# A change to a kernel

A Trainium2 kernel in raw Bass. Each change is traced through the code before it is run; then its result is given, and at the end why.

## The inputs

From the reference program:

~~~python
D_MODEL = 1024
BATCH = 1
SEQ = 256
DEPTH = 2
GRID_W = 64
CTX_LEN = 256
N_MIXERS = 4
ALPHA = (2 * DEPTH) ** 0.25
BETA = (8 * DEPTH) ** -0.25
LN_EPS = 1e-5
RMS_EPS = 1e-6
NEG_INF = -1e30
ROPE_THETA = 10000.0
Q_BLOCK = 128
F32 = jnp.float32
HGRN_HEADS = 8
HGRN_DK = D_MODEL // HGRN_HEADS
HGRN_DV = D_MODEL // HGRN_HEADS
GLA_CHUNK = 64
SWA_Q_HEADS = 16
SWA_KV_HEADS = 4
SWA_HEAD_DIM = D_MODEL // SWA_Q_HEADS
SWA_WINDOW = 128
NA_HEADS = 16
NA_HEAD_DIM = D_MODEL // NA_HEADS
NA_WIN_ROWS = 8
NA_WIN_COLS = 16
GQA_Q_HEADS = 8
GQA_KV_HEADS = 2
GQA_HEAD_DIM = D_MODEL // GQA_Q_HEADS
PEER_HEADS = 8
PEER_NKEYS = 128
PEER_N = PEER_NKEYS * PEER_NKEYS
PEER_DQ = 256
PEER_TOPK = 16
PEER_CHUNK = 128
kernel_name = 'hybrid_diffusion_hgrn2_swa_natten_gqa_peer'
_drawn_inputs = setup_inputs
def setup_inputs(seed: int = 0) -> dict:
    key = jax.random.key(seed)
    ks = iter(jax.random.split(key, 32))
    nrm = lambda shape, scale: jax.random.normal(next(ks), shape, F32) * scale
    occ = [len(range(m, DEPTH, N_MIXERS)) for m in range(N_MIXERS)]
    d = D_MODEL
    out_scale = d ** -0.5 * BETA
    return {
        'x': nrm((BATCH, SEQ, d), 1.0),
        'c': nrm((BATCH, d), 1.0),
        'ctx': nrm((BATCH, CTX_LEN, d), 1.0),
        'c_ctx': nrm((d,), 1.0),
        'mod_w': nrm((DEPTH, d, 6 * d), d ** -0.5),
        'mod_b': nrm((DEPTH, 6 * d), 0.02),
        'ln_g': 1.0 + nrm((DEPTH, 2, d), 0.02),
        'ln_b': nrm((DEPTH, 2, d), 0.02),
        'peer_wq': nrm((DEPTH, d, PEER_HEADS * PEER_DQ), d ** -0.5),
        'peer_keys': nrm((DEPTH, PEER_HEADS, 2, PEER_NKEYS, PEER_DQ // 2), (PEER_DQ // 2) ** -0.5),
        'peer_u': nrm((DEPTH, PEER_N, d), d ** -0.5),
        'peer_v': nrm((DEPTH, PEER_N, d), BETA),
        'hgrn_w_in': nrm((occ[0], d, 5 * d), d ** -0.5),
        'hgrn_lb_logits': nrm((DEPTH + 1, HGRN_HEADS * HGRN_DK), 0.1),
        'hgrn_norm_g': 1.0 + nrm((occ[0], HGRN_DV), 0.02),
        'hgrn_w_out': nrm((occ[0], d, d), out_scale),
        'swa_w_in': nrm((occ[1], d, (SWA_Q_HEADS + 2 * SWA_KV_HEADS) * SWA_HEAD_DIM), d ** -0.5),
        'swa_sink': nrm((occ[1], SWA_Q_HEADS), 0.1),
        'swa_w_out': nrm((occ[1], SWA_Q_HEADS * SWA_HEAD_DIM, d), out_scale),
        'na_w_in': nrm((occ[2], d, 3 * NA_HEADS * NA_HEAD_DIM), d ** -0.5),
        'na_rpb': nrm((occ[2], NA_HEADS, 2 * NA_WIN_ROWS - 1, 2 * NA_WIN_COLS - 1), 0.02),
        'na_w_out': nrm((occ[2], NA_HEADS * NA_HEAD_DIM, d), out_scale),
        'gqa_w_in': nrm((occ[3], d, (GQA_Q_HEADS + 2 * GQA_KV_HEADS) * GQA_HEAD_DIM), d ** -0.5),
        'gqa_q_norm': 1.0 + nrm((occ[3], GQA_HEAD_DIM), 0.02),
        'gqa_k_norm': 1.0 + nrm((occ[3], GQA_HEAD_DIM), 0.02),
        'gqa_w_out': nrm((occ[3], GQA_Q_HEADS * GQA_HEAD_DIM, d), out_scale),
    }
def setup_inputs(seed=0):
    import zlib
    import numpy as np
    out = dict(_drawn_inputs(seed))
    spreads = {}
    factors = {'hgrn_lb_logits': 7.898, 'hgrn_norm_g': 3.844, 'swa_sink': 64.0}
    for name, (base, spread) in spreads.items():
        noise = np.random.default_rng([zlib.crc32(name.encode()), seed]).standard_normal(out[name].shape)
        drawn = base * np.exp(spread * noise) if base else spread * noise
        out[name] = __import__('jax').numpy.asarray(drawn.astype(out[name].dtype))
    for name, factor in factors.items():
        out[name] = (out[name] * factor).astype(out[name].dtype)
    return out
~~~

## The kernel

This version passes the check below. Parts that the changes do not touch are left out, as marked.

~~~python
from contextlib import ExitStack
import numpy as np
import concourse.bass as bass
from concourse import mybir
F32 = mybir.dt.float32
F32R = mybir.dt.float32r
U32 = mybir.dt.uint32
U8 = mybir.dt.uint8
ALU = mybir.AluOpType
ACT = mybir.ActivationFunctionType
AX = mybir.AxisListType
P = 128
D = 1024
KT = D // P
SEQ = 256
CTX = 256
TOK = SEQ + CTX
NB = TOK // P
DEPTH = 2
# ... lines 20 to 24 left out
CHUNKS = 6
# ... lines 26 to 31 left out
RING_G = 4
# ... lines 33 to 40 left out
ACT_T = 3
NK = 128
# ... lines 43 to 47 left out
C_ID, C_IOTA, C_ONE, C_ROT, C_COS, C_SIN, C_MASK = 0, 128, 256, 384, 512, 768, 1024
# ... lines 49 to 51 left out
        self.eng, self.sem, self.base, self.k = eng, sem, 0, 0
# ... lines 53 to 57 left out
    def link(self, ins):
        self.did(ins)
        self.wait()
    def enter(self, i, per):
        self.start = self.base + self.k
        self.base, self.k, self.per = self.start + i * per, 0, per
    def leave(self, n):
        assert self.k == self.per, (self.k, self.per)
        self.base, self.k = self.start + n * self.per, 0
def build(nc, a):
    ctx = ExitStack()
    with ctx:
        def sem(name):
            return ctx.enter_context(nc.semaphore(name))
# ... lines 72 to 79 left out
        modcol = sb("modcol", [P, DEPTH, 96])
        small = sb("small", [P, 160])
# ... lines 82 to 86 left out
        h_hi, h_lo = h_parts[:, 0, :, :], h_parts[:, 1, :, :]
        p_hi = sb("p_hi", [P, 2, ND_MAX], F32R)
        p_lo = sb("p_lo", [P, 2, ND_MAX], F32R)
        banks = [ctx.enter_context(nc.psum_tensor(f"bank{i}", [P, 512], F32)) for i in range(8)]
# ... lines 91 to 96 left out
        ident = const[:, C_ID:C_ID + P]
        iota = const[:, C_IOTA:C_IOTA + P]
        mean_w = const[:, C_ONE:C_ONE + P]
        W = [0, WSLOT]
        A_HT = 2 * WSLOT
# ... lines 102 to 112 left out
        hT = ar(A_HT, 4096, k=KT, t=TOK)
        oT = ar(A_OT, 4096, k=KT, t=TOK)
        xtok = ar(W[1], 4096, b=NB, d=D)
        A_LN = A_HD + 2048
        ln_x = ar(A_LN, 4096, b=NB, d=D)
        ln_t = ar(A_LN + 4096, 4096, s=4, d=D)
        ln_m = ar(A_LN + 8192, 2048, s=2, d=D)
        ln_g = ar(A_LN + 10240, 1024)
        ln_b = ar(A_LN + 11264, 1024)
        cond = small[:, 0:16].rearrange("p (s k) -> p s k", s=2)
        lb = small[:, 16:24]
        omlb = small[:, 24:32]
        ng = small[:, 32:33]
        lgt = small[:, 33:57].rearrange("p (r h) -> p r h", r=3)
        sink = small[:, 57:73]
        stat = small[:, 73:153]
        neg_half = small[:, 153:154]
# ... lines 130 to 144 left out
        wm_b = sem("mod_sums")
        modT_a = sem("mod_rows_turned")
# ... lines 147 to 150 left out
        mod_c = sem("mod_columns")
        x_in = sem("x_loaded")
        xT_pe = sem("x_transposed")
        hT_done = sem("hT_ready")
        hT_h = sem("hT_high")
# ... lines 156 to 178 left out
        rbc = sem("head_scales_spread")
# ... lines 180 to 186 stand in the diff
        ln_o = sem("ln_finished")
        x_out = sem("x_stored")
        x1T = sem("tokens_transposed")
        h1 = sem("tokens_modulated")
        hh = sem("tokens_high_part")
        hl = sem("tokens_low_part")
# ... lines 193 to 205 left out
        ch_t = sem("choices_transposed")
# ... lines 207 to 213 stand in the diff
        gin_in = [sem(f"gates_loaded{i}") for i in range(2)]
# ... lines 215 to 232 left out
        y_ac = [sem(f"expert_outputs{i}") for i in range(2)]
        qk_pe = sem("swa_projected")
        qk_sb = sem("swa_copied")
# ... lines 236 to 248 left out
        B_HF = 2 * WSLOT
# ... lines 250 to 255 left out
        hf = ar(B_HF, 4096, k=KT, t=TOK)
# ... lines 257 to 280 left out
        oh_j = ar(6144, 2048, s=2, d=D)
# ... lines 282 to 286 left out
        y_tok = ar(B_HF + 5120, 1024)
# ... lines 288 to 291 left out
        WOUT_ORDER = [[(0, 1), (1, 1), (0, 0), (1, 0), (2, 0), (3, 0), (2, 1), (3, 1)], [(0, 1), (0, 0), (1, 0), (1, 1)]]
        Y_BLOCK = [[max(k for k, x in enumerate(o) if x[0] == b) + 1 for b in range(len(o) // 2)] for o in WOUT_ORDER]
# ... lines 294 to 299 left out
        def wt(slot):
            return ar(W[slot], KT * WCOLS, k=KT, n=WCOLS)
        def wh(slot):
            return ar(W[slot], WSLOT, k=KT, n=HCOLS)
        ORDER = ([("head", i) for i in range(HEADS)]
# ... lines 305 to 308 left out
        def tiles8(buf, slot):
            return buf[:, slot, :].rearrange("p (t j) -> p t j", t=8)
# ... lines 311 to 321 left out
        wm = ar(A_HT + 2 * D, 2 * D, s=2, d=D)
# ... lines 323 to 330 stand in the diff
        modT = arena[0:32, A_KC + 512:A_KC + 512 + 2 * P].rearrange("p (s d) -> p s d", s=2)
        def mcol(layer, s, chunk, k):
            n = 2 * (chunk * KT + k) + s
            return modcol[:, layer, n:n + 1]
        def hd(slot, off, n):
            return arena[:, A_HD + slot * HD + off:A_HD + slot * HD + off + n]
        O_Q, O_QD, O_KD, O_C, O_G, O_V, O_AT = 0, 512, 1536, 2560, 4608, 5120, 5632
# ... lines 338 to 350 left out
        CHAIN = FW + BW
# ... lines 352 to 357 left out
        rawq = ar(A_C1 + 1024, 1024, s=2, t=512)
# ... lines 359 to 371 left out
        BLOCKS = [[0, 1, 2, 3], [2, 3]]
        DENSE = [[1, 2, 3], [2, 3]]
        STREAMS = [[0, 1], [1]]
        TS = [slice(0, TOK), slice(256, TOK)]
        DS = [slice(P, TOK), slice(256, TOK)]
        ND = [384, 256]
        H1_BASE = [0, 16]
        PS_BASE = [0, 16]
# ... lines 380 to 385 stand in the diff
        GROUPS = NK // 8
# ... lines 387 to 397 left out
        def _(sp):
            def tile(name, i):
                k = RING[(name, i)]
                s = k % 2
                was, at = ORDER[k - 2]
# ... lines 403 to 448 left out
            def ln_rows(layer, which, streams, base, blocks, src):
                chunk = 2 if which == 0 else 5
                at = (layer * CHUNKS + chunk) * D
                sp.wait_ge(ln_o, base)
# ... lines 453 to 459 stand in the diff
                for i in range(2):
                    tile(["wq0", "wq1"][p], i)
                sp.dma_start(kp.rearrange("p m n -> p (m n)"), a["keys"][p]).then_inc(keys_in, 16)
            def mod_block(i, ring):
                sp.wait_ge(wm_b, i + 1)
                sp.dma_start(ring[:, i % 2, :], a["wm"][i]).then_inc(wm_in[i % 2], 16)
            def x_of(b):
                return a["ctx"][0, b * P:b * P + P, :] if b < 2 else a["x"][0, (b - 2) * P:(b - 1) * P, :]
# ... lines 468 to 474 stand in the diff
                tile(names, 3)
                sp.wait_ge(qw_l, 16 * (p + 1))
                N0, K0, nB = p * PAIRS, KA[p], KA[p] // 8
                def load(name, j, raw, q, done):
                    sp.dma_start(raw[:, q, :], a[name][p, j]).then_inc(done[q], 16)
# ... lines 480 to 507 left out
                at = (CHUNKS + [2, 5][p]) * D
# ... lines 509 to 554 left out
                def ln_row(i):
                    at = CHUNKS * D * p + 5 * D
                    if i < 2:
                        sp.dma_start(ln_m[:, i, :], modd[i, at:at + D].partition_broadcast(P)).then_inc(ln_min, 16)
                    elif i == 2:
                        sp.dma_start(ln_g, a["ln_g"][p, 1].partition_broadcast(P)).then_inc(ln_in, 16)
                    elif i == 3:
                        sp.dma_start(ln_b, a["ln_b"][p, 1].partition_broadcast(P)).then_inc(ln_in, 16)
                    elif i < 6:
                        sp.dma_start(cb_e[:, i - 4, :], cs[i - 4, :].partition_broadcast(P)).then_inc(cb_in, 16)
                def experts_and_row(j, q, N):
                    experts(j, q, N)
# ... lines 567 to 572 stand in the diff
                        group(n, experts)
                    with sp.Fori(8, GROUPS - 1) as n:
# ... lines 575 to 581 stand in the diff
                    if j == NK - 5:
                        sp.wait_ge(p_do[1], 1 + N0 + PAIRS - 4)
                        gates(NK // 4 - 1, 1)
# ... lines 585 to 587 left out
                if p == 0:
# ... lines 589 to 607 stand in the diff
            for i in range(M_WOUT + 2, M_LOOP):
                mod_block(i, wm)
            peer_first(0)
# ... lines 611 to 617 stand in the diff
            peer_first(1)
            peer(1)
            sp.wait_ge(x_out, 32)
        @block.tensor
        def _(pe):
            mm = nc.tensor.matmul
# ... lines 624 to 640 left out
            for i in range(FIRST):
# ... lines 642 to 645 left out
                for k in range(KT):
                    last = mm(banks[i % 2][0:2, :], cond[:, :, k], w[:, k, :], start=(k == 0), stop=(k == KT - 1))
                last.then_inc(mod_pe, 1)
# ... lines 649 to 664 stand in the diff
                    pe.wait_ge(hw_l, 5 * g + (c + 1))
                out = banks[c][:, :]
                for k in range(4 * half, 4 * half + 4):
                    for i, (w, x) in enumerate(((w_hi, h_hi[:, k, :]), (w_hi, h_lo[:, k, :]), (w_lo, h_hi[:, k, :]))):
# ... lines 669 to 770 left out
            pe.wait_ge(mod_c, 2)
# ... lines 772 to 774 left out
            for h in range(HEADS):
                pe.wait_ge(rdiag, h + 1)
                mm(banks[h % 4][:, :], mean_w, rmsdiag(h), start=True, stop=True).then_inc(rbc, 1)
# ... lines 778 to 794 stand in the diff
# ... lines 795 to 797 left out
# ... lines 798 to 803 stand in the diff
# ... lines 804 to 816 left out
                for g in range(16):
                    query_unit(g)
# ... lines 819 to 825 stand in the diff
# ... lines 826 to 855 left out
                with pe.Fori(0, ND[p] // 16) as n:
# ... lines 857 to 867 stand in the diff
                    pe.wait_ge(p_l[q], 1 + N + 1)
                    pe.wait_ge(v_l[q], 1 + N + 1)
                    for b in range(nd):
                        for half in range(2):
# ... lines 872 to 888 left out
                for j in range(NK - 7, NK):
                    if j + 1 < NK:
# ... lines 891 to 898 stand in the diff
                for m in range(4):
# ... lines 900 to 905 stand in the diff
                    pe.wait_ge(qk_sb, n_qk + 1)
                    if n_qk == 0:
                        pe.wait_ge(swa_c, 16)
                    mm(banks[2 + n_qk % 2][:, 0:SEQ], rot, rawq[:, n_qk % 2, 0:SEQ], start=True, stop=True).then_inc(rot_pe, 1)
                    n_qk += 1
            w = arrived("qkv", 2)
            for m in range(2):
                pe.wait_ge(rope, n_qk - 1)
                for k in range(KT):
                    last = mm(banks[n_qk % 2][:, :], wt(w)[:, k, m * P:(m + 1) * P], hT[:, k, :], start=(k == 0), stop=(k == KT - 1))
                last.then_inc(qk_pe, 1)
                pe.wait_ge(qk_sb, n_qk + 1)
                mm(banks[2 + n_qk % 2][:, 0:SEQ], rot, rawq[:, n_qk % 2, CTX:TOK], start=True, stop=True).then_inc(rot_pe, 1)
                n_qk += 1
            for b in range(NB):
                for k in range(KT):
                    last = mm(banks[4 + b // 2][:, (b % 2) * 256:(b % 2 + 1) * 256], hT[:, k, b * P:(b + 1) * P], wt(w)[:, k, 256:512],
# ... lines 923 to 925 left out
            def att_scores(i):
                kv, b = ATT[i // 4]
                j, half, bank = 4 * (kv // 2) + i % 4, kv % 2, banks[i % 4]
                cols = slice(b * P, (b + 1) * P)
# ... lines 930 to 969 left out
        def _(act):
            af_ = nc.scalar.activation
            in_hand(act, ON_ACT)
            act.wait_ge(setup_t, 1)
            af_(cond.rearrange("p s k -> p (s k)"), banks[2][:, 0:16], ACT.Sigmoid).then_inc(setup_a, 1)
# ... lines 975 to 994 stand in the diff
            def sigmoid(g, slot, c):
                off = (O_Q, coff(0) + TOK, coff(0), O_G)[c]
                act.wait_ge(proj, 4 * g + c + 1)
                af_(hd(slot, off, TOK), banks[c][:, :], ACT.Sigmoid).then_inc(sig, 1)
            def values(g, slot, n):
                act.wait_ge(vproj, 2 * g + n)
                af_(hd(slot, O_V, TOK), banks[7][:, :], ACT.Copy).then_inc(vsb, 1)
# ... lines 1002 to 1051 left out
            def peer(p):
                blocks, nd = BLOCKS[p], len(DENSE[p])
                def high_w(g):
                    if g >= 16:
                        return
                    i, m = g // 4, g % 4
                    k = RING[(["wq0", "wq1"][p], i)]
                    if m == 0:
                        act.wait_ge(w_loaded[k % 2], 16 * (k // 2 + 1))
# ... lines 1061 to 1078 stand in the diff
                        high_w(g + 4)
                        act.wait_ge(qw_pe, 16 * p + g + 1)
                        if i or p:
                            act.wait_ge(ps_pe, PS_BASE[p] + len(blocks) * i)
                        af_(qp[:, m, TS[p]], banks[QB[m]][:, TS[p]], ACT.Copy).then_inc(pq_sb, 1)
                    for n, b in enumerate(blocks):
                        act.wait_ge(ps_pe, PS_BASE[p] + len(blocks) * i + n + 1)
                        af_(sc[:, b, 4 * i:4 * i + 4, :].rearrange("p m n -> p (m n)"), banks[4 + n % 2][:, :], ACT.Copy).then_inc(ps_sb, 1)
# ... lines 1087 to 1121 left out
                for n in range(nd):
                    act.wait_ge(ch_t, CH_BASE[p] + n + 1)
                    ins = af_(ijw[:, :, n * P:(n + 1) * P], banks[6 + n % 2][:, 0:3 * P].rearrange("p (c t) -> p c t", c=3), ACT.Copy)
                    ins.then_inc(ch_sb, 1)
                def weigh(q, n):
                    act.wait_ge(coleq[q], n + G_BASE[p] + 1)
                    for t in range(ACT_T):
# ... lines 1129 to 1135 stand in the diff
                        act.wait_ge(g_out[c], 1 + 16 * (SPILLED[p][c] + k))
                    for half in range(2):
                        act.wait_ge(g_pe[q], 1 + 2 * (n + G_BASE[p]) + half + 1)
                        t0 = 16 * (at % 2) + 8 * q + 4 * half
                        dst = gb[:, c, :, t0:t0 + 4, :].rearrange("p j t f -> p t j f")
                        af_(dst, banks[2 * q + half][:, :].rearrange("p (t j f) -> p t j f", t=4, f=4), ACT.Copy).then_inc(g_sb[q], 1)
# ... lines 1142 to 1172 left out
                for j in range(K0):
                    raw, done = (v_raw, v_in) if j % 4 < 2 else (u_raw, u_in)
                    step(j % 2, j // 2 + N0, (j + 1) % 2, (j + 1) // 2 + N0, j + 1 >= K0, False, raw, done, N0 + K0 // 4 + j // 4)
                step(0, K0 // 2 + N0, 1, K0 // 2 + N0, more=K0 > 0)
                if p == 0:
# ... lines 1178 to 1180 left out
                    af_(p_tok, s_tok, ACT.Gelu_apprx_tanh).then_inc(dots_a, 1)
# ... lines 1182 to 1185 left out
                        steps8(n)
# ... lines 1187 to 1193 stand in the diff
                    act.wait_ge(rope, i - 1)
                n = SEQ if i < 8 else TOK
                af_(rawq[:, i % 2, 0:n], banks[i % 2][:, 0:n], ACT.Copy).then_inc(qk_sb, 1)
            act.wait_ge(qk_pe, 14)
            for i in range(2):
                ins = af_(v1[:, 2 * i:2 * i + 2, :].rearrange("p b c -> p (b c)"), banks[4 + i][:, :], ACT.Copy)
            ins.then_inc(qk_sb, 1)
            def exponentials(i):
                G, x = i // 4, i % 4
                st = stat[:, (G % 2) * 20:(G % 2) * 20 + 20]
# ... lines 1204 to 1225 left out
        def _(dve):
# ... lines 1227 to 1335 left out
            def states(h, slot):
# ... lines 1337 to 1339 left out
                for d in range(2):
                    dve.wait_ge(ds, 1 + 2 * h + d + 1)
                    for i in range(3):
# ... lines 1343 to 1345 left out
                        else:
                            ins = V.scalar_tensor_tensor(STr[:, 3 * d + i, :], STr[:, 3 * d + i - 1, :], decay(d, CHAIN[3 * d + i]), src, ALU.mult, ALU.add)
# ... lines 1348 to 1384 left out
            for h in range(HEADS):
                if h >= 2:
                    dve.wait_ge(rbc, h - 1)
                V.tensor_tensor(rmsdiag(h).rearrange("p (b t) -> p b t", b=NB), ident.unsqueeze(1).broadcast_to([P, NB, P]),
                                stat[:, h * NB:(h + 1) * NB].unsqueeze(2).broadcast_to([P, NB, P]), ALU.mult).then_inc(rdiag, 1)
                if h:
                    dve.wait_ge(rbc, h)
# ... lines 1392 to 1398 stand in the diff
                    if y_need:
                        dve.wait_ge(y_pe, y_need[i])
                    for half in range(2):
# ... lines 1402 to 1408 stand in the diff
                        did(V.bn_stats(st[:, 6 * half:6 * half + 6], ln_x[:, b, 512 * half:512 * half + 512]))
                    st_.wait()
                    link(V.bn_aggr(st[:, 12:14], st[:, 0:12]))
                    link(V.tensor_scalar(st[:, 15:16], st[:, 12:13], -1.0, None, ALU.mult))
                    V.tensor_scalar(st[:, 13:14], st[:, 13:14], LN_EPS, None, ALU.add).then_inc(ln_v, 1)
                def back(i, b):
# ... lines 1415 to 1434 stand in the diff
                          lambda v, i, x: V.match_replace(x, v[:, 0:8], x, LOWEST),
                          lambda v, i, x: V.max(v[:, 8:16], x),
                          lambda v, i, x: V.max_index(i[:, 8:16], v[:, 8:16], x))
                for stage in stages:
# ... lines 1439 to 1452 stand in the diff
                    dve.wait_ge(wm_b, 2 + M_LOOP)
                    m = modcol[:, 1, 2 * KT:4 * KT]
                    V.tensor_scalar(m, m, 1.0, None, ALU.add).then_inc(mod_c, 1)
# ... lines 1456 to 1628 left out
                    dve.wait_ge(p_cols, 8)
# ... lines 1630 to 1636 stand in the diff
                        elif j + 1 in TAIL_M:
# ... lines 1638 to 1644 stand in the diff
                    dve.wait_ge(wm_b, 2 + M_ALL)
# ... lines 1646 to 1655 stand in the diff
            link(V.tensor_copy(ident_r, ident))
# ... lines 1657 to 1678 left out
            def maxima(G):
                kv = ATT[G][0]
                st = stat[:, (G % 2) * 20:(G % 2) * 20 + 20]
# ... lines 1682 to 1690 left out
            def normalise(G):
                st = stat[:, (G % 2) * 20:(G % 2) * 20 + 20]
# ... lines 1693 to 1704 left out
            for G in range(8):
                normalise(G)
                if G < 7:
                    maxima(G + 1)
# ... lines 1709 to 1716 stand in the diff
            def norms(base, blocks):
# ... lines 1718 to 1724 stand in the diff
            G.tensor_tensor(ms, ms, neg_half.broadcast_to([P, HEADS * NB]), ALU.pow).then_inc(rms_p, 1)
            norms(0, range(4))
            def peer(p):
                for i in range(4):
                    w = wt(RING[(["wq0", "wq1"][p], i)] % 2)
                    for m in range(4):
                        pool.wait_ge(qw_h, 16 * p + 4 * i + m + 1)
                        hi, lo = weight_parts(m)
                        G.tensor_tensor(lo, w[:, :, m * P:(m + 1) * P], hi, ALU.subtract).then_inc(qw_l, 1)
                for j in range(KA[p]):
                    q, N = j % 2, p * PAIRS + j // 2
                    lo, raw, hi = (u_lo, u_raw, u_hi) if j % 4 < 2 else (v_lo, v_raw, v_hi)
                    pool.wait_ge(u_h[q], N + 1)
                    G.tensor_tensor(lo[:, q, :], raw[:, q, :], hi[:, q, :], ALU.subtract).then_inc(u_l[q], 1)
                pool.wait_ge(ch_sb, CH_BASE[p] + len(DENSE[p]))
                with pool.Fori(0, ND[p] // 16) as n:
                    for q in range(2):
# ... lines 1742 to 1748 stand in the diff
                    for x in range(2 * PH * TOPK):
                        c = x % RING_G
                        if x >= RING_G:
                            pool.wait_ge(row_use[c], x // RING_G)
                        G.indirect_dma_start(rows[:, c, :], None, a["ug"] if x < PH * TOPK else a["v"].rearrange("l j i d -> (l j i) d"),
                                             bass.IndirectOffsetOnAxis(ap=rowno[:, x // (PH * TOPK), x % (PH * TOPK):x % (PH * TOPK) + 1], axis=0)
                                             ).then_inc(row_in[c], 16)
                norms(LN_BASE[p], BLOCKS[p])
# ... lines 1757 to 1788 left out
def kernel(**inputs):
# ... lines 1790 to 1804 left out
    whd = tiles(w5[:, [0, 2, 3, 4, 1]].transpose(0, 2, 1, 3).reshape(D, HEADS * HCOLS), HCOLS)
    u = x["peer_u"].reshape(DEPTH, P, NK, KT, P).transpose(0, 2, 4, 3, 1).reshape(DEPTH, NK, P, D)
    v = x["peer_v"].reshape(DEPTH, P, NK, D).transpose(0, 2, 1, 3)
# ... lines 1808 to 1817 stand in the diff
    args = {k[3:]: nc.dram_tensor(k, v.shape, mybir.dt.from_np(v.dtype), kind="ExternalInput").ap() for k, v in arrays.items()}
    args["out"] = nc.dram_tensor("out", (1, SEQ, D), F32, kind="ExternalOutput").ap()
# ... lines 1820 to 1822 left out
~~~

## The check

Each version is built for the chip and then run in the instruction-level simulator with its race detector on. The run must end, and the outputs must be finite and agree with the reference within bounds. A version can fail by a data race, a semaphore race, a deadlock, NaN or inf, wrong values, a read of memory that it has not written, or a refusal by the build. The simulator fills memory that was never written with NaN and refuses most reads of bytes that still belong to an earlier tile.

## Change 1, to the kernel above

~~~diff
--- before.py
+++ after.py
@@ -180,7 +180,10 @@
         onorm = sem("head_normalised")
         ln_in = sem("ln_rows_loaded")
         ln_min = sem("ln_modulation_loaded")
-        ln_res = [sem(f"ln_residual_loaded{i}") for i in range(NB)]
+        ln_res = sem("ln_residuals_loaded")
+        ln_q = sem("ln_inverse_deviations")
+        ln_n = sem("ln_rows_normalised")
+        lncol_in = sem("ln_columns_loaded")
         y_pe = sem("mixer_output")
         ln_v = sem("ln_variances")
         ln_p = sem("ln_scales")
@@ -207,7 +210,8 @@
         ch_sb = sem("choices_copied")
         onehot = [sem(f"onehots{i}") for i in range(2)]
         coleq = [sem(f"column_onehots{i}") for i in range(2)]
-        colw = [sem(f"columns_weighed{i}") for i in range(2)]
+        colw_a = sem("columns_weighed_act")
+        colw_p = sem("columns_weighed_pool")
         g_pe = [sem(f"gate_products{i}") for i in range(2)]
         g_sb = [sem(f"gates_stored{i}") for i in range(2)]
         g_out = [sem(f"gates_written{i}") for i in range(2)]
@@ -323,8 +327,12 @@
         wm_out = v_parts[:, 1, :]
         BLOCKS_M = 4
         TAIL_M = [122, 123, 125, 127]
+        TAIL_A = [0, 2, 4, 7, 9, 12, 15, 16]
         sums = small[:, 113:113 + 2 * BLOCKS_M]
         few = small[:, 113:118]
+        folded = small[:, 121:137].rearrange("p (k s) -> p k s", s=2)
+        lncol = modcol[:, 0, 0:32].rearrange("p (x k) -> p x k", x=4)
+        lncol1 = modcol[:, 0, 32:48].rearrange("p (x k) -> p x k", x=2)
         M_WOUT, M_NORM, M_LOOP, M_ALL = 32, 40, 48, 80
         spare = ar(A_KC + 768, D)
         cb_e, wm_e, spare_e = ar(A_HD, 2 * D, s=2, d=D), ar(A_LN + 4096, 2 * D, s=2, d=D), ar(A_LN + 6144, D)
@@ -380,6 +388,7 @@
         CH_BASE = [0, 3]
         G_BASE = [0, 24]
         LN_BASE = [4, 10]
+        LN_DONE = [4, 8]
         PAIRS = NK // 2
         SPILLS = [[6, 7], [4, 5]]
         SPILLED = [[0, 0], SPILLS[0]]
@@ -453,7 +462,7 @@
                 for s in streams:
                     sp.dma_start(ln_m[:, s, :], modd[s, at:at + D].partition_broadcast(P)).then_inc(ln_min, 16)
                 for b in blocks:
-                    sp.dma_start(ln_x[:, b, :], src(b)).then_inc(ln_res[b], 16)
+                    sp.dma_start(ln_x[:, b, :], src(b)).then_inc(ln_res, 16)
                 sp.dma_start(ln_g, a["ln_g"][layer, which].partition_broadcast(P)).then_inc(ln_in, 16)
                 sp.dma_start(ln_b, a["ln_b"][layer, which].partition_broadcast(P)).then_inc(ln_in, 16)
             def peer_first(p):
@@ -468,7 +477,7 @@
             def peer(p):
                 names = ["wq0", "wq1"][p]
                 if p == 0:
-                    sp.wait_ge(ln_o, 4)
+                    sp.wait_ge(ln_v, 4)
                     for x, chunk in enumerate((4, 3)):
                         sp.dma_start(ln_m[:, x, :], modd[0, chunk * D:(chunk + 1) * D].partition_broadcast(P)).then_inc(tok_rows, 16)
                 tile(names, 2)
@@ -567,6 +576,7 @@
                     ln_row((j - 2) % 8)
                 if p == 0:
                     sp.wait_ge(tok_done, 1)
+                    sp.wait_ge(ln_o, 4)
                     sp.wait_ge(mod1_out, 16)
                     group(nB, experts_and_row)
                     with sp.Fori(nB + 1, 8) as n:
@@ -575,7 +585,7 @@
                         group(n, experts, mods=True)
                 else:
                     sp.wait_ge(mod1_out, 32)
-                    ln_rows(p, 1, STREAMS[p], LN_BASE[p], [], x_of)
+                    ln_rows(p, 1, STREAMS[p], LN_DONE[p], [], x_of)
                     with sp.Fori(nB, GROUPS - 1) as n:
                         group(n, experts)
                 for j in range(NK - 6, NK):
@@ -589,19 +599,21 @@
                     sp.wait_ge(y_ac[1], 1 + PAIRS)
                     for i in range(2):
                         tile("qkv", i)
-                    sp.wait_ge(ln_o, 8)
+                    sp.wait_ge(xT_pe, 2 * KT)
                 else:
                     for k, b in enumerate(BLOCKS[p]):
-                        sp.wait_ge(ln_o, LN_BASE[p] + k + 1)
+                        sp.wait_ge(ln_o, LN_DONE[p] + k + 1)
                         sp.dma_start(a["out"][0, (b - 2) * P:(b - 1) * P, :], ln_x[:, b, :]).then_inc(x_out, 16)
             for i in range(2):
                 tile("wout0", i)
+            sp.dma_start(modcol[:, 0, 0:32], a["lncol"][:, 0:32]).then_inc(lncol_in, 16)
             sp.wait_ge(y_done, 1 + HEADS)
             sp.wait_ge(modT_a, 1)
             for s in range(2):
                 rows = modd[s, 2 * D:CHUNKS * D].rearrange("(x d) -> x d", d=P)
                 sp.dma_start(rows, modT[:, s, :]).then_inc(mod_out, 16)
             sp.wait_ge(mod_out, 32)
+            sp.dma_start(modcol[:, 0, 32:48], a["lncol"][:, 32:48]).then_inc(lncol_in, 16)
             for i in range(M_WOUT, M_WOUT + 2):
                 mod_block(i, wm)
             ln_rows(0, 0, [0, 1], 0, range(4), x_of)
@@ -611,7 +623,7 @@
             peer(0)
             sp.dma_start(c1, a["const"][:, C_KEEP:C_ALL]).then_inc(swa_c, 16)
             tile("qkv", 2)
-            ln_rows(1, 0, [1], 8, [], x_of)
+            ln_rows(1, 0, [1], 6, [], x_of)
             for i in range(2):
                 tile("wout1", i)
             sp.wait_ge(at_o, 8)
@@ -649,16 +661,14 @@
                 if i:
                     mod_turn(i - 1)
             mod_turn(FIRST - 1)
-            def transpose_x(layer, need, src):
-                pe.wait_ge(x_in, need)
-                for k in range(KT):
-                    if k >= 2:
-                        pe.wait_ge(hT_done, 2 * (8 * layer + k - 1))
-                    for b in range(NB):
-                        last = nc.tensor.transpose(banks[k % 2][:, b * P:(b + 1) * P], src[:, b, k * P:(k + 1) * P], ident)
-                    last.then_inc(xT_pe, 1)
-                pe.wait_ge(hT_done, 16 * (layer + 1))
-            transpose_x(0, 64, xtok)
+            pe.wait_ge(x_in, 64)
+            for k in range(KT):
+                if k >= 2:
+                    pe.wait_ge(hT_done, 2 * (k - 1))
+                for b in range(NB):
+                    last = nc.tensor.transpose(banks[k % 2][:, b * P:(b + 1) * P], xtok[:, b, k * P:(k + 1) * P], ident)
+                last.then_inc(xT_pe, 1)
+            pe.wait_ge(hT_done, 2 * KT)
             def proj_piece(g, c, half):
                 w_hi, w_lo = weight_parts(c % 2)
                 if half == 0:
@@ -778,17 +788,19 @@
             pe.wait_ge(onorm, HEADS)
             pe.wait_ge(modT_a, 1)
             mixer_out("wout0", oT, WOUT_ORDER[0])
+            def turn_normalised(base, streams, made, made_base, done):
+                for x, stream in enumerate(streams):
+                    pe.wait_ge(ln_n, base + 2 * x + 2)
+                    for k in range(KT):
+                        if x or k >= 2:
+                            pe.wait_ge(made, made_base + KT * x + k - 1)
+                        for i in range(2):
+                            at = (2 * stream + i) * P
+                            last = nc.tensor.transpose(banks[k % 2][:, at:at + P], ln_t[:, 2 * x + i, k * P:(k + 1) * P], ident)
+                        last.then_inc(done, 1)
             def peer(p):
                 blocks, nd = BLOCKS[p], len(DENSE[p])
-                per = len(STREAMS[p])
-                pe.wait_ge(ln_o, LN_BASE[p])
-                for k in range(KT):
-                    if k >= 2:
-                        pe.wait_ge(h1, H1_BASE[p] + per * (k - 1))
-                    for b in blocks:
-                        last = nc.tensor.transpose(banks[k % 2][:, b * P:(b + 1) * P], ln_x[:, b, k * P:(k + 1) * P], ident)
-                    last.then_inc(x1T, 1)
-                pe.wait_ge(hl, 8 * (p + 1))
+                turn_normalised(LN_BASE[p] - 4 * (1 - p), STREAMS[p], h1, H1_BASE[p], x1T)
                 def query_unit(g):
                     i, m = g // 4, g % 4
                     if g >= 4:
@@ -798,6 +810,8 @@
                     out = banks[QB[m]][:, TS[p]]
                     n3 = 0
                     for k in range(KT):
+                        if g == 0:
+                            pe.wait_ge(hl, 8 * p + k + 1)
                         for w, h in ((w_hi, h_hi), (w_hi, h_lo), (w_lo, h_hi)):
                             last = mm(out, w[:, k, :], h[:, k, TS[p]], start=(n3 == 0), stop=(n3 == 3 * KT - 1))
                             n3 += 1
@@ -819,7 +833,7 @@
                     if g % 4 == 0 and g:
                         key_scores(g // 4 - 1)
                 key_scores(3)
-                pe.wait_ge(mod_c, 3 + p)
+                pe.wait_ge(mod_c, [4, 6][p])
                 pe.wait_ge(pq_sb, 16 * (p + 1))
                 at = 16 * [2, 5][p]
                 nc.tensor.transpose(banks[6][0:8, 0:P], modcol[:, 1, at + 1:at + 16:2], ident).then_inc(mod_t, 1)
@@ -857,11 +871,13 @@
                     for q in range(2):
                         N = n + G_BASE[p]
                         pe.wait_ge(onehot[q], N + 1)
-                        pe.wait_ge(colw[q], 2 * N + 2)
+                        pe.wait_ge(colw_a, 2 * N + (q + 1))
                         pe.wait_ge(g_sb[q], 1 + 2 * N)
                         for half in range(2):
                             for t in range(4 * half, 4 * half + 4):
                                 out = banks[2 * q + half][:, (t % 4) * NK:(t % 4 + 1) * NK]
+                                if t == ACT_T:
+                                    pe.wait_ge(colw_p, 2 * N + (q + 1))
                                 last = mm(out, tiles8(oh_i, q)[:, t, :], tiles8(oh_j, q)[:, t, :], start=True, stop=True)
                             last.then_inc(g_pe[q], 1)
                 def outputs(q, N, first, final):
@@ -891,8 +907,7 @@
                         scores((j + 1) % 2, (j + 1) // 2 + N0)
                     outputs(j % 2, j // 2 + N0, False, j == NK - 1)
             peer(0)
-            pe.wait_ge(ln_o, 8)
-            transpose_x(1, 64, ln_x)
+            turn_normalised(4, [0, 1], hT_done, 2 * KT, xT_pe)
             n_qk = 0
             for i in range(2):
                 w = arrived("qkv", i)
@@ -900,6 +915,8 @@
                     if n_qk >= 2:
                         pe.wait_ge(rope, n_qk - 1)
                     for k in range(KT):
+                        if n_qk == 0:
+                            pe.wait_ge(hT_done, 3 * KT + k + 1)
                         last = mm(banks[n_qk % 2][:, 0:SEQ], wt(w)[:, k, m * P:(m + 1) * P], hT[:, k, CTX:TOK],
                                   start=(k == 0), stop=(k == KT - 1))
                     last.then_inc(qk_pe, 1)
@@ -975,20 +992,27 @@
             af_(condrow, condraw, ACT.Sigmoid).then_inc(setup_a, 1)
             act.wait_ge(setup_v, 2)
             af_(lgt, lgt, ACT.Exp).then_inc(setup_a, 1)
-            def modulate_x(layer):
-                act.wait_ge(mod_c, 1 + 2 * layer)
+            def modulate_x():
+                act.wait_ge(mod_c, 1)
                 for k in range(KT):
-                    act.wait_ge(xT_pe, 8 * layer + k + 1)
+                    act.wait_ge(xT_pe, k + 1)
                     for s in range(2):
                         cols = slice(s * CTX, (s + 1) * CTX)
                         af_(hT[:, k, cols], banks[k % 2][:, cols], ACT.Identity,
-                            scale=mcol(layer, s, 1, k), bias=mcol(layer, s, 0, k)).then_inc(hT_done, 1)
-                    if layer == 0:
-                        act.wait_ge(hT_done, 2 * (k + 1))
-                        af_(h_hi[:, k, :], hT[:, k, :], ACT.Copy).then_inc(hT_h, 1)
+                            scale=mcol(0, s, 1, k), bias=mcol(0, s, 0, k)).then_inc(hT_done, 1)
+                    act.wait_ge(hT_done, 2 * (k + 1))
+                    af_(h_hi[:, k, :], hT[:, k, :], ACT.Copy).then_inc(hT_h, 1)
+            def normalise_row(base, i, b):
+                st = stat[:, i * 20:i * 20 + 20]
+                act.wait_ge(ln_p, base + i + 1)
+                af_(ln_t[:, i, :], ln_x[:, b, :], ACT.Identity, scale=st[:, 14:15], bias=st[:, 16:17]).then_inc(ln_n, 1)
+            def modulate(layer, k, s, out, chunk, done):
+                cols = slice(s * CTX, (s + 1) * CTX)
+                af_(out[:, k, cols], banks[k % 2][:, cols], ACT.Identity,
+                    scale=mcol(layer, s, chunk + 1, k), bias=mcol(layer, s, chunk, k)).then_inc(done, 1)
             def high_w(slot, c):
                 af_(weight_parts(VAL if c == 4 else c % 2)[0], wh(slot)[:, :, c * P:(c + 1) * P], ACT.Copy).then_inc(hw_h, 1)
-            modulate_x(0)
+            modulate_x()
             act.wait_ge(w_loaded[0], 16)
             for c in range(2):
                 high_w(0, c)
@@ -1061,18 +1085,34 @@
                     if i:
                         act.wait_ge(qw_pe, 16 * p + g - 3)
                     af_(weight_parts(m)[0], wt(k % 2)[:, :, m * P:(m + 1) * P], ACT.Copy).then_inc(qw_h, 1)
-                for g in range(4):
-                    high_w(g)
-                act.wait_ge(mod_c, 2 + 2 * p)
-                for k in range(KT):
-                    act.wait_ge(x1T, 8 * p + k + 1)
-                    for s in STREAMS[p]:
-                        cols = slice(s * CTX, (s + 1) * CTX)
-                        af_(hf[:, k, cols], banks[k % 2][:, cols], ACT.Identity,
-                            scale=mcol(p, s, 4, k), bias=mcol(p, s, 3, k)).then_inc(h1, 1)
-                for k in range(KT):
-                    act.wait_ge(h1, H1_BASE[p] + len(STREAMS[p]) * (k + 1))
-                    af_(h_hi[:, k, TS[p]], hf[:, k, TS[p]], ACT.Copy).then_inc(hh, 1)
+                base, tail = [0, 8][p], KT * (1 - p)
+                if p == 0:
+                    for i in range(2):
+                        normalise_row(base, i, i)
+                    act.wait_ge(mod_c, 3)
+                    act.wait_ge(wm_b, 2 + M_LOOP)
+                    for k in range(KT):
+                        act.wait_ge(x1T, k + 1)
+                        modulate(0, k, 0, hf, 3, h1)
+                    high_w(0)
+                    high_w(1)
+                    normalise_row(base, 2, 2)
+                    high_w(2)
+                    high_w(3)
+                    normalise_row(base, 3, 3)
+                else:
+                    for g in range(4):
+                        high_w(g)
+                    act.wait_ge(mod_c, 6)
+                    for i in range(2):
+                        normalise_row(base, i, 2 + i)
+                for k in range(KT + 1):
+                    if k < KT:
+                        act.wait_ge(x1T, 16 * p + tail + k + 1)
+                        modulate(p, k, 1, hf, 3, h1)
+                    if k:
+                        act.wait_ge(h1, H1_BASE[p] + tail + k)
+                        af_(h_hi[:, k - 1, TS[p]], hf[:, k - 1, TS[p]], ACT.Copy).then_inc(hh, 1)
                 for i in range(4):
                     for m in range(4):
                         g = 4 * i + m
@@ -1129,7 +1169,7 @@
                         at = 16 * n + (8 * q + t)
                         w_t = ijw[:, 2, at:at + 1] if isinstance(n, int) else ijw[:, 2, bass.ds(at, 1)]
                         ins = af_(tiles8(oh_j, q)[:, t, :], tiles8(oh_j, q)[:, t, :], ACT.Copy, scale=w_t)
-                    ins.then_inc(colw[q], 1)
+                    ins.then_inc(colw_a, 1)
                 def store(q, n, at, k):
                     c = at // 2
                     if q == 0 and at % 2 == 0:
@@ -1187,7 +1227,14 @@
                 for j in range(NK - 7, NK):
                     step(j % 2, j // 2 + N0, (j + 1) % 2, (j + 1) // 2 + N0, more=(j + 1 < NK))
             peer(0)
-            modulate_x(1)
+            for s in range(2):
+                for i in range(2 * s, 2 * s + 2):
+                    normalise_row(4, i, i)
+                if s == 0:
+                    act.wait_ge(mod_c, 5)
+                for k in range(KT):
+                    act.wait_ge(xT_pe, KT + KT * s + k + 1)
+                    modulate(1, k, s, hT, 0, hT_done)
             for i in range(10):
                 act.wait_ge(qk_pe, i + 1)
                 if i >= 2:
@@ -1392,7 +1439,7 @@
                     V.tensor_tensor(oT[:, h - 1, :], banks[(h - 1) % 4][:, :], oT[:, h - 1, :], ALU.mult).then_inc(onorm, 1)
             dve.wait_ge(rbc, HEADS)
             V.tensor_tensor(oT[:, HEADS - 1, :], banks[(HEADS - 1) % 4][:, :], oT[:, HEADS - 1, :], ALU.mult).then_inc(onorm, 1)
-            def norms(call, base, blocks, ysrc, stream, y_need=None):
+            def norms(call, base, blocks, ysrc, stream, y_need=None, kept=None):
                 dve.wait_ge(ln_min, [32, 64, 80, 96][call])
                 def front(i, b):
                     st = stat[:, (i % 4) * 20:(i % 4) * 20 + 20]
@@ -1402,7 +1449,7 @@
                         cols = slice(512 * half, 512 * half + 512)
                         did(V.tensor_tensor(ln_t[:, i % 4, cols], ysrc(i, half), ln_m[:, stream(b), cols], ALU.mult))
                     if call == 0:
-                        dve.wait_ge(ln_res[b], 16)
+                        dve.wait_ge(ln_res, 64)
                     st_.wait()
                     link(V.scalar_tensor_tensor(ln_x[:, b, :], ln_x[:, b, :], ALPHA, ln_t[:, i % 4, :], ALU.mult, ALU.add))
                     for half in range(2):
@@ -1415,20 +1462,37 @@
                     st = stat[:, (i % 4) * 20:(i % 4) * 20 + 20]
                     if i == 0:
                         dve.wait_ge(ln_in, 32 * (call + 1))
-                    link(V.scalar_tensor_tensor(ln_t[:, i % 4, :], ln_x[:, b, :], st[:, 15:16], ln_g, ALU.add, ALU.mult))
+                    if call < 3:
+                        dve.wait_ge(ln_n, base + i + 1)
+                    link(V.scalar_tensor_tensor(ln_x[:, b, :], ln_x[:, b, :], st[:, 15:16], ln_g, ALU.add, ALU.mult))
                     dve.wait_ge(ln_p, base + i + 1)
-                    V.scalar_tensor_tensor(ln_x[:, b, :], ln_t[:, i % 4, :], st[:, 14:15], ln_b, ALU.mult, ALU.add).then_inc(ln_o, 1)
+                    V.scalar_tensor_tensor(ln_x[:, b, :], ln_x[:, b, :], st[:, 14:15], ln_b, ALU.mult, ALU.add).then_inc(ln_o, 1)
                 for i in range(0, len(blocks), 2):
                     if call == 0 and i == 2:
                         for k in range(KT):
                             mod_one(M_NORM + k, cb[:, 1, :], wm, mod_col(2 * KT + k), mod_col(2 * KT + k))
                     front(i, blocks[i])
+                    if call == 1 and i == 0:
+                        dve.wait_ge(y_ac[1], 1 + PAIRS)
                     front(i + 1, blocks[i + 1])
-                    back(i, blocks[i])
-                    back(i + 1, blocks[i + 1])
+                def finish_rows(some):
+                    for i in some:
+                        back(i, blocks[i])
+                return finish_rows
+            def fold(layer, chunk, cols, streams):
+                n = len(streams)
+                m = modcol[:, layer, 16 * chunk:16 * chunk + 32].rearrange("p (c k s) -> p c k s", c=2, s=2)[:, :, :, streams[0]:streams[-1] + 1]
+                g, b = (cols[:, x, :].unsqueeze(2).broadcast_to([P, KT, n]) for x in range(2))
+                t = folded[:, :, 0:n]
+                link(V.tensor_tensor(t, m[:, 1], b, ALU.mult))
+                link(V.tensor_tensor(m[:, 0], m[:, 0], t, ALU.add))
+                V.tensor_tensor(m[:, 1], m[:, 1], g, ALU.mult).then_inc(mod_c, 1)
             for k in range(KT):
                 mod_pair(M_WOUT + k, cb, wm, spare, KT + k)
-            norms(0, 0, list(range(4)), lambda i, half: banks[2 * i + half][:, :], lambda b: b // 2, Y_BLOCK[0])
+            dve.wait_ge(modT_a, 1)
+            dve.wait_ge(lncol_in, 16)
+            fold(0, 3, lncol[:, 0:2], [0, 1])
+            ln0 = norms(0, 0, list(range(4)), lambda i, half: banks[2 * i + half][:, :], lambda b: b // 2, Y_BLOCK[0])
             def top16(rows):
                 stages = (lambda v, i, x: V.max(v[:, 0:8], x),
                           lambda v, i, x: V.max_index(i[:, 0:8], v[:, 0:8], x),
@@ -1439,14 +1503,18 @@
                     for v, i, x in rows:
                         did(stage(v, i, x))
                     st_.wait()
-            def peer(p):
+            def peer(p, finish_rows):
                 blocks, nb = BLOCKS[p], len(BLOCKS[p])
                 b0 = blocks[0]
+                if p == 0:
+                    finish_rows([0, 1])
                 for k in range(KT):
                     dve.wait_ge(hh, 8 * p + k + 1)
                     V.tensor_tensor(h_lo[:, k, TS[p]], hf[:, k, TS[p]], h_hi[:, k, TS[p]], ALU.subtract).then_inc(hl, 1)
+                finish_rows([2, 3] if p == 0 else [0, 1])
                 if p == 0:
                     dve.wait_ge(tok_rows, 32)
+                    dve.wait_ge(ln_o, 4)
                     link(V.tensor_tensor(h_tok, ln_m[:, 0, :], ln_x[:, 0, :], ALU.mult))
                     V.tensor_tensor(h_tok, h_tok, ln_m[:, 1, :], ALU.add).then_inc(tok_done, 1)
                     dve.wait_ge(tok_done, 1)
@@ -1630,7 +1698,7 @@
                 for j in range(NK - 7, NK):
                     step(j, j % 2, j // 2 + N0, gate_in(0, j), (j + 1) % 2, (j + 1) // 2 + N0, more=(j + 1 < NK))
                     if p == 0:
-                        for x in range(2 * (j - NK + 7), 2 * (j - NK + 7) + (2 if j < NK - 1 else 4)):
+                        for x in range(TAIL_A[j - NK + 7], TAIL_A[j - NK + 8]):
                             add_row(GROUPS - 1, x)
                         if j == TAIL_M[0] - 1:
                             mod_pair(M_ALL - 4, cb_e, wm_e, spare_e, KT - 1)
@@ -1638,7 +1706,8 @@
                             x = TAIL_M.index(j + 1)
                             n = [0, 6 * KT - 1, 5 * KT - 2, 5 * KT - 1][x]
                             mod_one(M_ALL - 4 + x, cb_e[:, 1, :], wm_e, mod_col(n), mod_col(n))
-                dve.wait_ge(y_ac[1], 1 + PAIRS * (p + 1))
+                if p:
+                    dve.wait_ge(y_ac[1], 1 + PAIRS * 2)
                 if p == 0:
                     for c in range(RING_G):
                         dve.wait_ge(row_use[c], 64)
@@ -1646,10 +1715,12 @@
                     dve.wait_ge(wm_c, 1 + 3 * 7)
                     m = modcol[:, 1, 8 * KT:10 * KT]
                     V.tensor_scalar(m, m, 1.0, None, ALU.add).then_inc(mod_c, 1)
-                    norms(1, LN_BASE[p], blocks, lambda i, half: banks[2 * i + half][:, :] if i else y_tok[:, 512 * half:512 * half + 512], lambda b: b // 2)
+                    fold(1, 0, lncol[:, 2:4], [0, 1])
+                    norms(1, LN_BASE[p], blocks, lambda i, half: banks[2 * i + half][:, :] if i else y_tok[:, 512 * half:512 * half + 512], lambda b: b // 2)([2, 3])
+                    fold(1, 3, lncol1, [1])
                 else:
-                    norms(3, LN_BASE[p], blocks, lambda i, half: banks[2 + 2 * i + half][:, :], lambda b: 1)
-            peer(0)
+                    norms(3, LN_BASE[p], blocks, lambda i, half: banks[2 + 2 * i + half][:, :], lambda b: 1)([0, 1])
+            peer(0, ln0)
             dve.wait_ge(swa_c, 16)
             for half in range(2):
                 did(V.tensor_reduce(half_rows[:, half:half + 1], ident[:, half * SWA_D:(half + 1) * SWA_D], AX.X, ALU.add))
@@ -1709,8 +1780,8 @@
                 if G:
                     out_copy(G - 1)
             out_copy(7)
-            norms(2, 8, [2, 3], lambda i, half: banks[2 * i + half][:, :], lambda b: 1, [8 + y for y in Y_BLOCK[1]])
-            peer(1)
+            ln2 = norms(2, 8, [2, 3], lambda i, half: banks[2 * i + half][:, :], lambda b: 1, [8 + y for y in Y_BLOCK[1]])
+            peer(1, ln2)
         @block.gpsimd
         def _(pool):
             G = nc.gpsimd
@@ -1718,7 +1789,9 @@
                 for i in range(len(blocks)):
                     st = stat[:, (i % 4) * 20:(i % 4) * 20 + 20]
                     pool.wait_ge(ln_v, base + i + 1)
-                    G.tensor_tensor(st[:, 14:15], st[:, 13:14], neg_half, ALU.pow).then_inc(ln_p, 1)
+                    G.tensor_tensor(st[:, 14:15], st[:, 13:14], neg_half, ALU.pow).then_inc(ln_q, 1)
+                    pool.wait_ge(ln_q, base + i + 1)
+                    G.tensor_tensor(st[:, 16:17], st[:, 15:16], st[:, 14:15], ALU.mult).then_inc(ln_p, 1)
             pool.wait_ge(setup_v, 2)
             pool.wait_ge(ms_a, 1 + HEADS)
             ms = stat[:, 0:HEADS * NB]
@@ -1742,7 +1815,7 @@
                         m = 8 - ACT_T
                         pool.wait_ge(coleq[q], n + G_BASE[p] + 1)
                         w_t = ijw[:, 2, bass.ds(16 * n + (8 * q + ACT_T), m)].unsqueeze(2).broadcast_to([P, m, NK])
-                        G.tensor_tensor(tiles8(oh_j, q)[:, ACT_T:8, :], tiles8(oh_j, q)[:, ACT_T:8, :], w_t, ALU.mult).then_inc(colw[q], 1)
+                        G.tensor_tensor(tiles8(oh_j, q)[:, ACT_T:8, :], tiles8(oh_j, q)[:, ACT_T:8, :], w_t, ALU.mult).then_inc(colw_p, 1)
                 if p == 0:
                     pool.wait_ge(idx_ok, 1)
                     pool.wait_ge(g_out[0], 1 + 16 * SPILLS[0][0])
@@ -1808,10 +1881,11 @@
     wm = [x["mod_w"][l].T.reshape(CHUNKS, KT, P, D) for l in range(DEPTH)]
     late = np.stack([wm[1][0], wm[1][5], wm[1][3:5].reshape(KT, 2, P, D)[:, 0], wm[1][3:5].reshape(KT, 2, P, D)[:, 1]], axis=1)
     wm = np.concatenate([wm[0][2:].reshape(-1, P, D), wm[1][1], wm[1][2], late.reshape(4 * KT, P, D)])
+    lncol = np.stack([x[n][l, w].reshape(KT, P).T for l, w in ((0, 0), (0, 1), (1, 0)) for n in ("ln_g", "ln_b")], axis=1).reshape(P, 6 * KT)
     keys = x["peer_keys"].transpose(0, 4, 1, 2, 3).reshape(DEPTH, P, 16 * NK)
     const, lvlmask = constants()
     arrays = {"x": x["x"], "ctx": x["ctx"], "c": x["c"], "c_ctx": x["c_ctx"], "mod_b": x["mod_b"], "ln_g": x["ln_g"],
-              "ln_b": x["ln_b"], "lb": x["hgrn_lb_logits"], "ng": x["hgrn_norm_g"], "sink": x["swa_sink"][0],
+              "ln_b": x["ln_b"], "lncol": lncol, "lb": x["hgrn_lb_logits"], "ng": x["hgrn_norm_g"], "sink": x["swa_sink"][0],
               "wst": wst, "wm": wm, "whd": whd, "u": u, "ug": x["peer_u"][0], "v": v, "keys": keys, "const": const, "lvlmask": lvlmask}
     arrays = {"in_" + k: np.ascontiguousarray(v) for k, v in arrays.items()}
     nc = bacc.Bacc("TRN2", target_bir_lowering=False, num_devices=1)
~~~

### Trace

1. The hunks in order.
 - Semaphores: `ln_res` becomes one, `ln_q`, `ln_n`, `lncol_in` are new, and `colw` becomes `colw_a` and `colw_p`.
 - Views: `folded` is `small[:,121:137]`. `lncol` and `lncol1` alias `modcol[:,0,0:32]` and `[32:48]`. `TAIL_A` and `LN_DONE` are new.
 - SP: residual loads share `ln_res`, some `ln_o` waits become `ln_v`, `xT_pe` or other `ln_o` counts, and two DMAs fill the `lncol` columns.
 - PE: `turn_normalised` reads `ln_t` into banks 0 and 1, with new `mod_c`, `hl`, `hT_done` and `colw` waits.
 - ACT: `normalise_row`, `modulate`, and a reordered start of `peer`.
 - DVE: `norms` returns the back half, `fold` rewrites `modcol`, and tail rows follow `TAIL_A`.
 - Pool: a second op per row writes `st[:,16:17]`; the weigh op increments `colw_p`.
 - Host: `lncol` is stacked and passed.

2. `ln_res`: four DMAs give 64, and DVE waits `ln_res, 64`. Only the full total is used, so no partial count is trusted. It closes.

3. `colw`: ACT adds 1 for q=0 and then q=1. For N=0, PE waits `colw_a` 1, then 2; for N=10, 21 and 22; for N=31 (the last of layer 1, base 24 plus `256//16 - 1` = 39 when counted properly), see step 4. `colw_p` follows the same formula, waited before `t == ACT_T`.

4. Correction of the last trip: layer 0 has 384//16 = 24 trips and layer 1 has 16, so N ends at 39 and the waits are 79 and 80. ACT and Pool each make 2 x 40 increments. They agree.

5. `TAIL_A = [0,2,4,7,9,12,15,16]`: seven steps cover x=0..15 once each. The old ranges 2,2,2,2,2,2,4 also covered 16.

6. LN counts. `ln_v` and `ln_p` run 4, 8, 10, 12 with bases 0, 4, 8, 10. `ln_o` now gains 4, 2 (`([2, 3])`), 2, 2, giving 4, 6, 8, 10. SP waits 0 and 6 in the mixer calls, `LN_DONE[1]`=8, then 9 and 10 for the stores. `ln_n` gains 4, 4, 2; `back` waits `base + i + 1`, at most 10, and call 3 skips it. All can be met.

7. Is the in-place `back` write of `ln_x` ordered after ACT's read? `dve.wait_ge(ln_n, base + i + 1)` closes it. In call 3 ACT does not read the row.

8. `folded` is 121:137, while stat slots 2 and 3 are 113:133 and 133:153. `fold(0,3)` and `fold(1,0)` precede the fronts. Does `fold(1,3)` overwrite columns ACT reads (127, 129, 147, 149)? `back(3)` waited `ln_n` 8, so both ACT reads are complete. It closes.

9. Pool writes column 14, waits `ln_q`, then reads it and writes column 16. Column 15 is written before the `ln_v` instruction. ACT waits `ln_p`. The order holds.

10. `turn_normalised` in layer 0: stream 0 adds 8 to `x1T` and stream 1 reaches 16. ACT waits 1..8, then `tail + k + 1` = 9..16. Its `h1` is 1..16, and PE waits `k-1` and `8+k-1`. In layer 1 the `x1T` waits are 17..24 and the `h1` base is 16. For the second mixer `xT_pe` is 9..24 and `hT_done` 17..32; PE's projection waits 25..32. No cycle appears. Banks 0 and 1 held row 0's y, which `front(0)` reads before `ln_v` 1.

11. `mod_c`: the old waits of 3 inside layer 0 and 4 in layer 1 imply two early increments. The new values are `fold(0,3)`=3, chunk 1 plus one=4, chunk 4 plus one=5, `fold(1,0)`=6, `fold(1,3)`=7. ACT waits only 5 before reading chunks 0 and 1. Is that a race? ACT first waits `ln_p` 5 and 6, which follow `ln_v` increments of DVE instructions issued after `fold(1,0)`. The Trainium skill's PSUM page states that VectorE's queue is strict FIFO and that engine-attached updates fire at completion. In `front`, `st_.wait()` and `link` also stand between. The chain closes it. ACT's 6 in layer 1 comes after the attention exchanges with DVE (`rope`), so 7 has been reached.

12. Overwriting layer 0 columns. Columns 0:32 were read by `modulate_x()`; SP's first DMA follows the `wout0` tiles, whose ring slots free only after head projections that use all of `hT`. Columns 32:48 and the folded columns are read by the row transposes; `modT_a` is waited on by SP and DVE. Both overwrites are ordered.

13. Host order is (0,0), (0,1), (1,0), each g then b. `lncol[:,0:2]`, `[:,2:4]` and `lncol1` fit the three folds in values. The `fold` algebra also fits: b times scale is added to shift, then scale is multiplied by g.

14. Which waits cover arrival of those columns? SP issues
 `sp.dma_start(modcol[:, 0, 0:32], ...).then_inc(lncol_in, 16)`,
 then waits `y_done`, `modT_a` and `mod_out`, and issues
 `sp.dma_start(modcol[:, 0, 32:48], ...).then_inc(lncol_in, 16)`.
 None of the SP waits is on `lncol_in`, so the first DMA may still be in flight. `mod_out` concerns other DMAs, and the DMA page says that DMAs are not ordered by queue.

15. The only wait on the new name is `dve.wait_ge(lncol_in, 16)`. Could DVE pass it before the second DMA is issued, making 16 unambiguous? Before it stand `mod_pair(M_WOUT + k, ...)` calls, whose blocks 32 and 33 SP issues with `mod_block(i, wm)` after the second DMA. So DVE always arrives with both issued. The semaphore can reach 16 from, say, 9 increments of the first and 7 of the second. The DMA page warns of exactly this: with two DMAs in flight on one semaphore, early engine completions of the later one fill the count. `fold(0,3)` may then read `lncol[:,0:2]` before it lands.

16. `lncol1` in `fold(1, 3, lncol1, [1])` needs the second DMA, total 32. No wait for 32 exists, since `lncol_in` is new and the diff has one wait. So that read is unordered with its writer, however late it comes.

17. Weighing: the counts of rows, transposes and gates hold. The ambiguous wait at 16 is structural on every schedule and is met first, at `fold(0,3)`; the unguarded `lncol1` read is a data race of the same origin, much later. The forecast is a semaphore race on `lncol_in`, with a data race as the near alternative. Regions such as `c1` against the late `ln_t` rows rest on omitted lines and carry no weight.

Verdict before the run: it fails with a semaphore race (chance of passing: 10 in 100).

### Result

The version failed with a data race.

~~~text
PsumBankConflict: PSUM bank conflict (core 0): Activation READ(bank0) and the earlier PE WRITE(bank0) both use PSUM bank 0, partitions 0-31, and nothing orders them: the earlier instruction is PE instruction #7933 and engine Activation is only synchronized with PE instructions through #7925.
Prior Instruction I-4515 :  PE Matmult wait:S[hT_ready]>=30 out=[dt.float32@bank0_set:[[512, 128], [1, 256]]] in=[dt.float32@arena_set+13056:[[34552, 128], [1, 256]], dt.float32@arena_set+2560:[[34552, 128], [1, 128]]] start_tensor_calc=False stop_tensor_calc=False tile_size=(128, 128) tile_position=(0, 0) 
Current Instruction I-8284 : ACT Activation wait:S[x_transposed]>=23 out=[dt.float32@arena_set+13568:[[34552, 128], [1, 256]]] in=[dt.float32@bank0_set+256:[[512, 128], [1, 256]], dt.float32@modcol_set+109:[[192, 128], [1, 1]], dt.float32@modcol_set+125:[[192, 128], [1, 1]], 0] func=ActivationFunctionType.Identity  update:S[hT_ready]++1
~~~

## Trying a fix

The message sets an ACT read of bank 0 against an earlier PE write there. ACT's wait `x_transposed` 23 is `KT + KT * s + k + 1` with s=1, k=6, reading columns 256:512. PE's wait `hT_ready` 30 is `3 * KT + k + 1` with k=5, in projection `n_qk == 0`, writing columns 0:256. From #7925, the last transpose of k=6, two transposes and six matmuls reach #7933. The added per-k wait guards `hT`, but not the bank that ACT still reads. Step 10 counted no cycle and missed this. PE must wait for bank 0's last read, count 31, before its first matmul; moving banks would also move ACT's copies. Separately, step 16's `lncol1` read stands: `fold(1, 3, ...)` has no wait for 32, so the one DVE wait is raised.

~~~diff
--- before.py
+++ after.py
@@ -917,5 +917,5 @@
                     for k in range(KT):
                         if n_qk == 0:
-                            pe.wait_ge(hT_done, 3 * KT + k + 1)
+                            pe.wait_ge(hT_done, 3 * KT + max(k + 1, KT - 1))
                         last = mm(banks[n_qk % 2][:, 0:SEQ], wt(w)[:, k, m * P:(m + 1) * P], hT[:, k, CTX:TOK],
                                   start=(k == 0), stop=(k == KT - 1))
@@ -1491,5 +1491,5 @@
                 mod_pair(M_WOUT + k, cb, wm, spare, KT + k)
             dve.wait_ge(modT_a, 1)
-            dve.wait_ge(lncol_in, 16)
+            dve.wait_ge(lncol_in, 32)
             fold(0, 3, lncol[:, 0:2], [0, 1])
             ln0 = norms(0, 0, list(range(4)), lambda i, half: banks[2 * i + half][:, :], lambda b: b // 2, Y_BLOCK[0])
~~~

Count 31 means that ACT has finished k=6, the last row in bank 0; k=7 uses bank 1, and the eighth matmul's wait of 32 precedes the next projection's writes there. ACT needs only transposes already issued, so no cycle arises. SP issues both column DMAs before blocks 32 and 33, which DVE consumes first, so 32 is reachable. Remaining risk: left-out regions such as `c1`, and layer 1 steps that the stop hid. Chance of passing: 77 in 100.

The patched version deadlocked.

~~~text
DeadlockException: Deadlock detected!
simulate(): machine quiescent with 69 timeline(s) still parked — deadlock:
  core 0 I-12446: parked on SemWait { wait: SyncWait { sync_type: semaphore, id: 169, ant_name: Some("tokens_high_part"), wait_mode: sem_ge_imm, wait_value: Some(9), wait_reg: None }, receive_overhead_ns: 7 }
  core 0 I-12448: parked on DeviceAcquire { device: Engine { engine: DVE, component: WAIT_STAGE }, role: OTHER, parts: DeviceParts { mask: 65535, mode: 0 } }
  core 0 I-12450: parked on DeviceAcquire { device: Engine { engine: DVE, component: WAIT_STAGE }, role: OTHER, parts: DeviceParts { mask: 65535, mode: 0 } }
  core 0 I-12452: parked on DeviceAcquire { device: Engine { engine: DVE, component: WAIT_STAGE }, role: OTHER, parts: DeviceParts { mask: 65535, mode: 0 } }
[cut]
~~~

### A second try, on top of the first

The bank 0 conflict is gone; another fault that it hid now shows. The message, cut after four lines, parks DVE I-12446 on `tokens_high_part` 9, which is `hh` for p=1, k=0. ACT raises it only after waiting for `x1T` 17, from PE's `turn_normalised`. There the base `LN_BASE[p] - 4 * (1 - p)` gives 0 for p=0 but 10 for p=1, so PE waits for `ln_n` 10 + 2 = 12. `normalise_row` raises `ln_n` by 4, 4 and 2, thus only to 10; call 3 raises none. PE never turns the rows, and ACT and DVE wait behind it. Step 6 had that total, but step 10 skipped this argument. The base must be 8, as in ACT's own `[0, 8][p]`; `LN_BASE` itself serves call 3 and must stay.

~~~diff
--- before.py
+++ after.py
@@ -801,5 +801,5 @@
             def peer(p):
                 blocks, nd = BLOCKS[p], len(DENSE[p])
-                turn_normalised(LN_BASE[p] - 4 * (1 - p), STREAMS[p], h1, H1_BASE[p], x1T)
+                turn_normalised([0, 8][p], STREAMS[p], h1, H1_BASE[p], x1T)
                 def query_unit(g):
                     i, m = g // 4, g % 4
~~~

PE now waits for `ln_n` 10, which ACT reaches after `ln_p` 9 and 10. Then `x1T` runs 17 to 24 and `h1` 17 to 24, so `hh` 9 to 16 follow and DVE goes on. Layer 0 keeps base 0. `LN_DONE` 8 and the stores' counts 9 and 10 are met. Remaining risk: layer 1 has not run past this point, so reuse of left-out regions, with `back` now later, may still race. Chance of passing: 80 in 100.

The patched version passed the check.

The run confirms that both faults are gone in the simulator (the patched version was not run on a chip). The bank patch cures its fault: the first matmul now waits for ACT's last read of bank 0, and only the eighth still waits for count 32. `[0, 8][p]` cures the deadlock. Raising `lncol_in` to 32 was not tested alone. The first try's statement that step 16's `lncol1` read stands is wrong by the DMA page's text, as shown below, so that line was not needed.

## Why change 1 failed

Before the change, `transpose_x(1, 64, ln_x)` ended with `pe.wait_ge(hT_done, 16 * (layer + 1))`, so all of ACT's reads preceded the projection. Disjoint columns do not help: the Trainium skill's PSUM page says that two engines on one bank and quadrant at once collide, with `PSUM_COLLISION`, status 1004 and wrong reads on a chip. For the second fault, a wait above all increments is never met; the old `ln_o` wait of 10 was reachable.

The trace in hindsight. Step 10 listed the waits per k on `hT` and never asked whether they also guard the bank being written, and step 1 never listed the removed final wait. Step 6's "All can be met" rested on `ln_n` in `back` alone; step 10 did not evaluate PE's wait in layer 1.

Steps 14 to 17 made `lncol_in` the verdict, yet the first run went past `fold(0,3)` with the wait at 16. Step 14 cited half of the DMA page: its HWDGE text says that an increment lands after every earlier write from that engine. The first load spans 128 partitions and the `mod_out` stores have 32 rows, so by that page each uses 16 engines. The full `mod_out` count then puts the first load and its increments before the second load is issued, and step 15's mixture of 9 and 7 cannot arise. Step 17's "on every schedule" was therefore wrong. Step 16 is right that no wait counts the second load, but its "unordered with its writer" is false by the same text. SP issues the four residual loads of `ln_rows(0, 0, ...)` after the second load, all of them span 128 partitions, and DVE waits `ln_res, 64` in `norms` call 0, long before `fold(1, 3, ...)`.

To carry over. When one wait for the whole is replaced by waits per k, check separately what it did for operands and for PSUM banks: at each early matmul, ask whether another engine can still be reading or writing any column of the bank it writes, in the same quadrants. Evaluate each new wait's count for each call, against the total of its increments.
